# A change to a kernel

A Trainium2 kernel in Tile. Each change is traced through the code before it is run; then its result is given, and at the end why.

## The inputs

From the reference program:

~~~python
D_MODEL = 1024
BATCH = 1
SEQ = 512
DEPTH = 1
DEC_BATCH = 1
DEC_SEQ = 1024
PAST_LEN = 128
MLA_HEADS = 8
QK_NOPE = 128
QK_ROPE = 64
QK_HEAD = QK_NOPE + QK_ROPE
V_HEAD = 128
Q_LORA = 384
KV_LORA = 256
MLA_WIDTH = MLA_HEADS * V_HEAD
ROPE_THETA = 10000.0
Q_BLOCK = 128
SSM_EXPAND = 2
SSM_INNER = SSM_EXPAND * D_MODEL
SSM_HEADDIM = 64
SSM_HEADS = SSM_INNER // SSM_HEADDIM
SSM_GROUPS = 4
SSM_STATE = 128
SSM_CONV_DIM = SSM_INNER + 2 * SSM_GROUPS * SSM_STATE
CONV_WIDTH = 5
CHUNK = 128
EPS = 1e-6
IN_SIZES = (Q_LORA, KV_LORA, QK_ROPE, MLA_WIDTH,
            SSM_INNER, SSM_CONV_DIM, SSM_HEADS, SSM_HEADS,
            D_MODEL, D_MODEL)
N_IN = Q_LORA + KV_LORA + QK_ROPE + MLA_WIDTH + SSM_INNER + SSM_CONV_DIM + 2 * SSM_HEADS + 2 * D_MODEL
kernel_name = 'hybrid_mla_ssd_gated_encoder'
~~~

The reference program's inputs, by name, type and shape:

~~~text
x_prompt: float32 [1, 512, 1024]
x_sample: float32 [1, 1024, 1024]
c_prompt: float32 [1, 1024]
c_sample: float32 [1, 1024]
norm_g: float32 [1, 1024]
w_ada: float32 [1, 1024, 3072]
b_ada: float32 [1, 3072]
w_in: float32 [1, 1024, 8960]
q_a_norm: float32 [1, 384]
w_q_up: float32 [1, 384, 1536]
kv_a_norm: float32 [1, 256]
w_kv_up: float32 [1, 256, 2048]
q_norm: float32 [1, 192]
k_norm: float32 [1, 192]
w_proj_a: float32 [1, 1024, 1024]
conv_w: float32 [1, 5, 3072]
conv_b: float32 [1, 3072]
dt_bias_f: float32 [1, 32]
dt_bias_b: float32 [1, 32]
a_log_f: float32 [1, 32]
a_log_b: float32 [1, 32]
d_f: float32 [1, 32]
d_b: float32 [1, 32]
ssm_norm: float32 [1, 2048]
w_proj_b: float32 [1, 2048, 1024]
w_out: float32 [1, 1024, 1024]
~~~

## The kernel

This version passes the check below. Parts that the changes do not touch are left out, as marked.

~~~python
from itertools import chain
import numpy as np
import concourse.bass as bass
import concourse.tile as tile
from concourse import bacc as _bacc, mybir
from concourse.bass_utils import run_bass_kernel_spmd
F32 = mybir.dt.float32
F32R = mybir.dt.float32r
U8 = mybir.dt.uint8
AF = mybir.ActivationFunctionType
ALU = mybir.AluOpType
AX = mybir.AxisListType
PSUM = bass.MemoryType.PSUM
DRAM = bass.MemoryType.DRAM
P = 128
T = 1536
W = 512
NW = 3
DM = 1024
KD = 8
H = 8
NOPE = 128
ROPE = 64
QH = 192
G = 4
E = 8
HH = 2
PPB = 10
RP = 0
RM0, RM1 = 0.45, 0.45
LAG = 1
SBB = 2
GI = 2
STG, KRB = 3, 2
ASC = 0.85
PHB = 3
VLAG = 2
ABB = 4
HLEAD = 3
SLAG = 0
XPB = 1
T1B = 1
TMPB = 1
STB = 1
MODV = ["ABABABAB"] * 3
NV = (0, 1)
ORDER = "l0 n0 l1 n1 a0 l2 m00 m10 a1 n2 m01 m11 m20 m21"
POOLSUB = ()
HEAD = 0
PEND = 0
NSTEP = 2
EBB = 2
WV = "SAV"
SB0 = 1
XDP = (0, 0, 0, 0, 0)
COFF = 3
DOFF = 3
TH0, LT0, AL0 = 4, 3, 2
KSB, GTB = 2, 1
NCH = 12
EPS = 1e-6
SEQS = ((0, 512), (512, 1024))
COLS = {}
_off = 0
for _n, _c in (("norm_g", 8), ("b_ada", 24), ("q_a", 3), ("kv_a", 2), ("conv_b", 24), ("conv_w", 120),
               ("ssm_norm", 16), ("d_f", 16), ("d_b", 16), ("qn", 1), ("kn", 1)):
    COLS[_n] = (_off, _c)
    _off += _c
NCOLS = _off
BLK_KRDT = 5
BLK_GATE = 6
BLK_Z = 14
BLK_XS = 30
BLK_B = 46
BLK_C = 50
BLK_GA = 54
BLK_GB = 62
NBLK = 70
def _body(nc, tc, A, O):
    V, S, GP, PE = nc.vector, nc.scalar, nc.gpsimd, nc.tensor
    pools = []
    def pool(name, bufs=1, space=None, side="left"):
        cm = tc.tile_pool(name=name, bufs=bufs, side=side) if space is None else tc.tile_pool(name=name, bufs=bufs, space=space)
        p = cm.__enter__()
        pools.append((name, cm))
        return p
    def close(*names):
        for name in names:
            i = max(i for i, (n, _) in enumerate(pools) if n == name)
            pools.pop(i)[1].__exit__(None, None, None)
    def r32(ap):
        return ap.bitcast(F32)
    def sub(out, a, b):
        V.tensor_tensor(out, a, b, op=ALU.subtract)
    def mm3(out, ah, al, bh, bl, first, last):
        PE.matmul(out, lhsT=ah, rhs=bh, start=first, stop=False)
        PE.matmul(out, lhsT=ah, rhs=bl, start=False, stop=False)
        PE.matmul(out, lhsT=al, rhs=bh, start=False, stop=last)
    def rstd(out, ss, n):
        S.activation(out, ss, AF.Ln, bias=epsc, scale=1.0 / n)
        S.activation(out, out, AF.Exp, scale=-0.5)
    const = pool("const")
    dram = pool("dram", space=DRAM)
    cols = const.tile([P, NCOLS], F32, name="cols")
    nc.sync.dma_start(out=cols, in_=A["cols"])
    rows = const.tile([P, 256], F32, name="rows")
    nc.sync.dma_start(out=rows, in_=A["rows"].partition_broadcast(P))
    cmat = const.tile([P, 5, P], F32, name="cmat")
    nc.sync.dma_start(out=cmat, in_=A["cmat"])
    maskb = const.tile([P, P], U8, name="maskb")
    ident, triF, triB, selL, selF = (cmat[:, i, :] for i in range(5))
    V.tensor_scalar(maskb, triF, -1.0, 1.0, op0=ALU.mult, op1=ALU.add)
    ones = const.tile([P, P], F32, name="ones")
    V.memset(ones, 1.0)
    epsc = const.tile([P, 1], F32, name="epsc")
    V.memset(epsc, EPS)
    half = const.tile([P, 8], F32, name="half")
    V.memset(half, -0.5)
    def col(name, i=0, n=1):
        o = COLS[name][0] + i
        return cols[:, o:o + n]
    cT = const.tile([P, KD, 2], F32, name="cT")
    nc.sync.dma_start(out=cT, in_=A["cT"])
    sc = const.tile([P, KD, 2], F32, name="sc")
    V.tensor_scalar(cT, cT, 0.5, None, op0=ALU.mult)
    S.activation(sc, cT, AF.Tanh)
    V.scalar_tensor_tensor(sc, sc, 1.0, cT, op0=ALU.add, op1=ALU.mult)
    cwh = const.tile([P, 144], F32, name="cwh")
    V.tensor_scalar(cwh, cols[:, COLS["conv_b"][0]:COLS["conv_b"][0] + 144], 0.5, None, op0=ALU.mult)
    dsum = const.tile([P, 16], F32, name="dsum")
    V.tensor_tensor(dsum, col("d_f", 0, 16), col("d_b", 0, 16), op=ALU.add)
    gqk = const.tile([P, 1], F32, name="gqk")
    V.tensor_tensor(gqk, col("qn"), col("kn"), op=ALU.mult)
    mod = const.tile([P, 2, KD, 2], F32, name="mod")
    gate = const.tile([P, KD, 2], F32, name="gate")
    qcT = [[dram.tile([P, W], F32, name=f"qcT{i}_{w}") for w in range(NW)] for i in range(5)]
    qnT = [[dram.tile([P, W], F32, name=f"qnT{i}_{w}") for w in range(NW)] for i in range(5)]
    krD = dram.tile([P, NCH, ROPE], F32, name="krD")
    sgA = [[dram.tile([P, W], F32, name=f"sgA{i}_{w}") for w in range(NW)] for i in range(8)]
    tga = [[dram.tile([P, W], F32, name=f"tga{i}_{w}") for w in range(NW)] for i in range(8)]
    tgb = [[dram.tile([P, W], F32, name=f"tgb{i}_{w}") for w in range(NW)] for i in range(8)]
    rsD = [[dram.tile([W], F32, name=f"rsD{i}_{w}") for w in range(NW)] for i in range(8)]
    aT = [[dram.tile([P, W], F32, name=f"aT{i}_{w}") for w in range(NW)] for i in range(8)]
    yT = [[dram.tile([P, W], F32, name=f"yT{i}_{w}") for w in range(NW)] for i in range(16)]
    arD = [dram.tile([64, P], F32, name=f"arD{c}") for c in range(NCH)]
    dtD = dram.tile([P, 4, 2, G, NCH * E], F32, name="dtD")
    xbD = [[dram.tile([P, W + P], F32, name=f"xbD{g}_{c}") for c in range(NCH)] for g in range(G)]
    sbD = [[dram.tile([P, W], F32, name=f"sbD{g}_{c}") for c in range(NCH)] for g in range(G)]
    scH = const.tile([P, KD, 2], F32R, name="scH")
    scL = const.tile([P, KD, 2], F32R, name="scL")
    V.tensor_copy(scH, sc)
    sub(scL, sc, r32(scH))
    hp = pool("hT")
    hH = [hp.tile([P, KD, W], F32R, name=f"hH{w}") for w in range(NW)]
    hL = [hp.tile([P, KD, W], F32R, name=f"hL{w}") for w in range(NW)]
    wp = pool("wp")
    mmp = pool("mmp", bufs=3, space=PSUM)
    smp = pool("smp", bufs=3, space=PSUM)
    p0 = pool("p0")
    xts = []
    def load_x(w):
        xt = p0.tile([P, KD, W], F32, name="xt", bufs=3)
        for q in range(2):
            nc.sync.dma_start(out=xt[:, 4 * q:4 * q + 4, :], in_=A["xT"][w, :, 4 * q:4 * q + 4, :])
        xts.append(xt)
    def norm_x(w):
        xt = xts[w]
        ss = p0.tile([P, W], F32, name="ss", bufs=2)
        eng = V if w in NV else GP
        for k in range(KD):
            if k == 0:
                S.activation(ss, xt[:, k, :], AF.Square)
            else:
                sq = p0.tile([P, W], F32, name="sq", bufs=3)
                S.activation(sq, xt[:, k, :], AF.Square)
                eng.tensor_tensor(ss, ss, sq, op=ALU.add)
        ps = smp.tile([P, W], F32, name="sm")
        PE.matmul(ps, lhsT=ones, rhs=ss, start=True, stop=True)
        rs = p0.tile([P, W], F32, name="rs", bufs=1)
        rstd(rs, ps, DM)
        V.tensor_tensor(xt, xt, rs.unsqueeze(1).broadcast_to([P, KD, W]), op=ALU.mult)
    def ada(hf):
        pss = [mmp.tile([2, W], F32, name="mm") for _ in range(2)]
        for k in range(KD):
            for j in range(2):
                o = (8 * j + 4 * hf) * P
                wa = p0.tile([P, W], F32, name="wa", bufs=8)
                nc.sync.dma_start(out=wa, in_=A["w_ada"][k, :, o:o + W])
                PE.matmul(pss[j], lhsT=sc[:, k, :], rhs=wa, start=k == 0, stop=k == KD - 1)
        pt = smp.tile([P, 2, 4, 2], F32, name="sm")
        for j in range(2):
            row = p0.tile([P, W], F32, name="row", bufs=2)
            S.copy(row[:2], pss[j])
            for m in range(4):
                PE.transpose(out=pt[:, j, m, :], in_=row[:2, m * P:(m + 1) * P], identity=ident[:2, :2])
        kk = slice(4 * hf, 4 * hf + 4)
        b4 = lambda name, i: col(name, i + 4 * hf, 4).unsqueeze(2).broadcast_to([P, 4, 2])
        V.tensor_tensor(mod[:, 1, kk], pt[:, 1], b4("b_ada", 8), op=ALU.add)
        V.scalar_tensor_tensor(mod[:, 1, kk], mod[:, 1, kk], 1.0, b4("norm_g", 0), op0=ALU.add, op1=ALU.mult)
        V.tensor_tensor(mod[:, 0, kk], pt[:, 0], b4("b_ada", 0), op=ALU.add)
    def modulate(w, hf):
        xt = xts[w]
        s = 0 if w == 0 else 1
        for k in range(4 * hf, 4 * hf + 4):
            if MODV[w][k] == "A":
                S.activation(xt[:, k, :], xt[:, k, :], AF.Identity, bias=mod[:, 0, k, s:s + 1], scale=mod[:, 1, k, s:s + 1])
                V.tensor_copy(hH[w][:, k, :], xt[:, k, :])
            else:
                V.tensor_scalar(xt[:, k, :], xt[:, k, :], mod[:, 1, k, s:s + 1], mod[:, 0, k, s:s + 1], op0=ALU.mult, op1=ALU.add)
                S.copy(hH[w][:, k, :], xt[:, k, :])
            (GP if (w, k) in POOLSUB else V).tensor_tensor(hL[w][:, k, :], xt[:, k, :], r32(hH[w][:, k, :]), op=ALU.subtract)
    for op in ORDER.split():
        dict(l=load_x, n=norm_x, a=ada, m=modulate)[op[0]](*map(int, op[1:]))
    close("p0")
    yp = pool("yp", bufs=2, space=PSUM)
    p1 = pool("p1")
    pS = pool("pb", side="right")
    def wsplit(src):
        ws = wp.tile([P, 4, P], F32, name="ws", bufs=2)
        nc.sync.dma_start(out=ws, in_=src)
        a = wp.tile([P, 4, P], F32R, name="wh", bufs=3)
        b = wp.tile([P, 4, P], F32R, name="wl", bufs=3)
        S.copy(a, ws)
        sub(b, ws, r32(a))
        return a, b
    def wblock(blk):
        return zip(*(wsplit(A["w_in"][blk, hf]) for hf in range(2)))
    def gate_ada(q):
        ps = smp.tile([2, W], F32, name="sm")
        for k in range(KD):
            wa = p1.tile([P, W], F32, name="raw0", bufs=1)
            nc.sync.dma_start(out=wa, in_=A["w_ada"][k, :, 16 * P + q * W:16 * P + (q + 1) * W])
            hl = p1.tile([P, 2 * W], F32, name="raw1", bufs=1).bitcast(F32R)
            ah, al = hl[:, :W], hl[:, W:]
            S.copy(ah, wa)
            sub(al, wa, r32(ah))
            mm3(ps, scH[:, k, :], scL[:, k, :], ah, al, k == 0, k == KD - 1)
            yield
        row = tmp("ft")
        S.copy(row[:2], ps)
        pt = smp.tile([P, 4, 2], F32, name="sm")
        for m in range(4):
            PE.transpose(out=pt[:, m, :], in_=row[:2, m * P:(m + 1) * P], identity=ident[:2, :2])
        gt = gate[:, 4 * q:4 * q + 4, :]
        V.tensor_tensor(gt, pt, col("b_ada", 16 + 4 * q, 4).unsqueeze(2).broadcast_to([P, 4, 2]), op=ALU.add)
        V.tensor_scalar(gt, gt, 0.5, None, op0=ALU.mult)
    def inproj_steps(blk, evac):
        wh, wl = wblock(blk)
        for w in range(NW):
            ps = mmp.tile([P, W], F32, name="mm")
            for k in range(KD):
                mm3(ps, wh[k // 4][:, k % 4, :], wl[k // 4][:, k % 4, :], hH[w][:, k, :], hL[w][:, k, :], k == 0, k == KD - 1)
            evac(w, ps)
            yield
    def inproj(blk, evac):
        for _ in inproj_steps(blk, evac):
            pass
    def tmp(name="tmp"):
        return (pS if name == "tmp" else p1).tile([P, W], F32, name=name, bufs=TMPB if name == "tmp" else 2)
    def chtile():
        return p1.tile([P, T], F32, name="ch", bufs=6)
    def rms_cols(tiles, gains, n, w, dst):
        ws_ = slice(w * W, (w + 1) * W)
        ss = None
        for t in tiles:
            q = tmp("zt")
            S.activation(q, t[:, ws_], AF.Square)
            if ss is None:
                ss = q
            else:
                V.tensor_tensor(ss, ss, q, op=ALU.add)
        ps = smp.tile([P, W], F32, name="sm")
        PE.matmul(ps, lhsT=ones, rhs=ss, start=True, stop=True)
        rs = tmp("zt")
        rstd(rs, ps, n)
        for t, g, d in zip(tiles, gains, dst):
            V.scalar_tensor_tensor(t[:, ws_], t[:, ws_], g, rs, op0=ALU.mult, op1=ALU.mult)
            nc.sync.dma_start(out=d[w], in_=t[:, ws_])
    def norm_qc(w):
        for js, name in (((3, 4), "kv_a"), ((0, 1, 2), "q_a")):
            ss = p1.tile([P, 2 * W], F32, name="raw1", bufs=1)
            ts = [p1.tile([P, W], F32, name="raw0", bufs=1), ss[:, W:]] if len(js) == 2 else \
                 [tmp("ft"), tmp("ft"), p1.tile([P, W], F32, name="raw0", bufs=1)]
            ss = ss[:, :W]
            for i, j in enumerate(js):
                nc.sync.dma_start(out=ts[i], in_=qcT[j][w])
                if i == 0:
                    S.activation(ss, ts[i], AF.Square)
                else:
                    sq = smp.tile([P, W], F32, name="sm")
                    S.activation(sq, ts[i], AF.Square)
                    V.tensor_tensor(ss, ss, sq, op=ALU.add)
            yield
            ps = smp.tile([P, W], F32, name="sm")
            PE.matmul(ps, lhsT=ones, rhs=ss, start=True, stop=True)
            rstd(ss, ps, len(js) * P)
            for i, j in enumerate(js):
                V.scalar_tensor_tensor(ts[i], ts[i], col(name, i), ss, op0=ALU.mult, op1=ALU.mult)
                nc.sync.dma_start(out=qnT[j][w], in_=ts[i])
            yield
    def evsplit(hi, lo, src):
        S.copy(hi, src)
        sub(lo, src, r32(hi))
    def early():
        nonlocal p2c, qtab, krr, skr, wk0
        p2c = pool("p2c", side="right")
        qtab = p2c.tile([P, 8, 4, 32], F32, name="qtab")
        krr = p2c.tile([P, NCH, ROPE], F32, name="krr")
        skr = p2c.tile([P, NCH], F32, name="skr")
        ca, cb = chtile(), chtile()
        rope = ca[:, 0:512].rearrange("p (b t r) -> p b t r", b=8, t=2)
        nc.sync.dma_start(out=rope, in_=A["rope"])
        ktab = ca[:, 512:1536].rearrange("p (b t r) -> p b t r", b=8, t=4)
        for tab, ro in ((ktab, 192), (qtab, 128)):
            for j, (tr, g0) in enumerate(((0, 0), (0, 32), (1, 32), (1, 0))):
                V.scalar_tensor_tensor(tab[:, :, j, :], rope[:, :, tr, :], -1.0 if j == 2 else 1.0,
                                       rows[:, ro + g0:ro + g0 + 32].unsqueeze(1).broadcast_to([P, 8, 32]), op0=ALU.mult, op1=ALU.mult)
        kr = cb[:, 0:768].rearrange("p (b r) -> p b r", b=NCH)
        nc.sync.dma_start(out=kr, in_=krD)
        krt = cb[:, 768:1536].rearrange("p (b r) -> p b r", b=NCH)
        kra = p1.tile([P, 2 * W], F32, name="raw1", bufs=1)[:, 0:768].rearrange("p (b r) -> p b r", b=NCH)
        S.activation(krt, kr, AF.Square)
        V.tensor_reduce(skr, krt, axis=AX.X, op=ALU.add)
        for (o, n) in SEQS:
            b0, nb = o // P, n // P
            bb = slice(b0, b0 + nb)
            V.tensor_tensor(kra[:, bb, :], kr[:, bb, :], ktab[:, :nb, 0:2, :].rearrange("p b t r -> p b (t r)"), op=ALU.mult)
            V.tensor_tensor(krt[:, bb, 0:32], kr[:, bb, 32:64], ktab[:, :nb, 2, :], op=ALU.mult)
            V.tensor_tensor(krt[:, bb, 32:64], kr[:, bb, 0:32], ktab[:, :nb, 3, :], op=ALU.mult)
        V.tensor_tensor(krr, kra, krt, op=ALU.add)
        load_qc(0, 0)
        wk0 = kv_weights(p2c, 0)
    QC = {}
    def loadsplit(pl, srcs, w):
        n = 6 if pl is p3 else 1
        hi = pl.tile([P, 4, W], F32R, name="hi", bufs=n)
        lo = pl.tile([P, 4, W], F32R, name="lo", bufs=n)
        for j in range(4):
            sg = pl.tile([P, W], F32, name="sg", bufs=4 if pl is p3 else 2)
            nc.sync.dma_start(out=sg, in_=srcs[j][w])
            evsplit(hi[:, j, :], lo[:, j, :], sg)
        return hi, lo
    def wq(src):
        ws = p3w.tile([P, 4, P], F32, name="ws", bufs=2)
        nc.sync.dma_start(out=ws, in_=src)
        a = p3w.tile([P, 4, P], F32R, name="wh", bufs=3)
        b = p3w.tile([P, 4, P], F32R, name="wl", bufs=3)
        evsplit(a, b, ws)
        return a, b
    def stage(src, n=W):
        sg = p2c.tile([P, W], F32, name="stg", bufs=STG)
        nc.sync.dma_start(out=sg[:, :n], in_=src)
        return sg[:, :n]
    def kv_weights(pl, hd):
        wkh = pl.tile([P, 2, 256], F32R, name="wkh", bufs=1 if pl is p2c else 2)
        wkl = pl.tile([P, 2, 256], F32R, name="wkl", bufs=1 if pl is p2c else 2)
        for k in range(2):
            evsplit(wkh[:, k, :], wkl[:, k, :], stage(A["w_kv"][hd, k], 256))
        return wkh, wkl
    def load_qc(si, w):
        o, n = SEQS[si]
        pq = p2c if (si, w) != (1, 0) else p2
        qh = pq.tile([P, 5, W], F32R, name="qh", bufs=1)
        ql = pq.tile([P, 5, W], F32R, name="ql", bufs=1)
        for j in (3, 4, 0, 1, 2):
            evsplit(qh[:, j, :], ql[:, j, :], stage(qnT[j][o // W + w]))
        QC[si, w] = (qh, ql)
    p2c = qtab = krr = skr = p2 = spp = wk0 = p3 = p3w = None
    kd = chtile()
    inproj(BLK_KRDT, lambda w, ps: S.copy(kd[:, w * W:(w + 1) * W], ps))
    NDT = 2 * G * NCH * E
    ND = G * NCH * E
    c5 = lambda t: t.rearrange("p (d g c e) -> p d g c e", d=2, g=G, c=NCH)
    fl = lambda t: t.rearrange("p d g c e -> p (d g c e)")
    s0, s1, s2 = chtile(), chtile(), chtile()
    d0 = [chtile(), chtile()]
    kr = s2[:, :NDT].rearrange("p (c r) -> p c r", c=NCH)
    dtr = c5(s0[:, :NDT])
    dta = [c5(d0[i // 2][:, (i % 2) * NDT:(i % 2 + 1) * NDT]) for i in range(4)]
    for q in range(3):
        ps = smp.tile([P, 4, P], F32, name="sm")
        for i in range(4):
            c = q * 4 + i
            PE.transpose(out=ps[:, i, :], in_=kd[:, c * P:(c + 1) * P], identity=ident)
        S.copy(kr[:, q * 4:(q + 1) * 4, :], ps[:, :, 0:ROPE])
        for d in range(2):
            V.tensor_tensor(dtr[:, d, :, q * 4:(q + 1) * 4, :],
# ... lines 388 to 394 left out
    S.activation(u, u, AF.Exp, scale=-1.0)
    zz = s1[:, :NDT]
    V.tensor_scalar(zz, u, 2.0, None, op0=ALU.add)
    V.reciprocal(zz, zz)
    V.tensor_tensor(zz, zz, u, op=ALU.mult)
    z2 = u
    V.tensor_tensor(z2, zz, zz, op=ALU.mult)
# ... lines 402 to 405 left out
    V.scalar_tensor_tensor(pq, pq, 1.0, zz, op0=ALU.add, op1=ALU.mult)
    V.tensor_scalar(x, x, 0.0, None, op0=ALU.max)
    dt = fl(dta[0])
    V.scalar_tensor_tensor(dt, pq, 2.0, x, op0=ALU.mult, op1=ALU.add)
    ea = pS.tile([P, 2, P], F32, name="cu", bufs=2)[:, 0, 0:64]
# ... lines 411 to 417 left out
    for d, (tri, sel) in enumerate(((triF, selL), (triB, selF))):
        ps = smp.tile([P, ND], F32, name="sm")
        PE.matmul(ps, lhsT=tri, rhs=a[:, d].rearrange("p g c e -> p (g c e)"), start=True, stop=True)
        ac = dta[1][:, d].rearrange("p g c e -> p (g c e)")
        S.copy(ac, ps)
        pl = smp.tile([P, ND], F32, name="sm")
        PE.matmul(pl, lhsT=sel, rhs=ac, start=True, stop=True)
        dc = dta[2][:, d].rearrange("p g c e -> p (g c e)")
        V.tensor_tensor(dc, pl, ac, op=ALU.subtract)
        V.tensor_scalar(dc, dc, 0.0, None, op0=ALU.min)
# ... lines 428 to 436 left out
    for c in range(NCH):
        ps = smp.tile([64, P], F32, name="sm")
        PE.transpose(out=ps, in_=act[:, c, :], identity=ident)
        ar = pS.tile([P, 2, P], F32, name="cu", bufs=2)[0:64, 0]
        S.copy(ar, ps)
        nc.sync.dma_start(out=arD[c], in_=ar)
    def filler(kind, i):
        if kind == "qc":
            def ev(w, ps):
                t = tmp("ft")
                S.copy(t, ps)
                nc.sync.dma_start(out=qcT[i][w], in_=t)
            return inproj_steps(i, ev)
        elif kind == "gate":
            def ev(w, ps):
                t = tmp("ft")
                S.activation(t, ps, AF.Tanh, scale=0.5)
                V.scalar_tensor_tensor(t, t, 1.0, ps, op0=ALU.add, op1=ALU.mult)
                nc.sync.dma_start(out=sgA[i][w], in_=t)
            return inproj_steps(BLK_GATE + i, ev)
        else:
            dst = tga if kind == "ga" else tgb
            def ev(w, ps):
                t = tmp("ft")
                S.activation(t, ps, AF.Tanh, scale=0.5)
                nc.sync.dma_start(out=dst[i][w], in_=t)
            return inproj_steps((BLK_GA if kind == "ga" else BLK_GB) + i, ev)
    fillers = [("qc", i) for i in range(5)] + [(k, i) for k in ("gate", "ga", "gb") for i in range(8)]
    cuts = (0, 7, 14, 21, 27)
    def conv_block(blk, out):
        tix = blk - BLK_XS
        raw1 = None
        def ev(w, ps):
            nonlocal raw1
            if w == 0:
                raw = p1.tile([P, W], F32, name="raw0", bufs=1)
                S.copy(raw, ps)
                conv(raw, 0, 512)
            else:
                if w == 1:
                    raw1 = p1.tile([P, 2 * W], F32, name="raw1", bufs=1)
                S.copy(raw1[:, (w - 1) * W:w * W], ps)
                if w == 2:
                    conv(raw1, 512, 1024)
        def conv(raw, o, n):
            acc = out[:, o:o + n]
            S.activation(acc, raw, AF.Identity, bias=cwh[:, tix:tix + 1], scale=cwh[:, 24 + 48 + tix:24 + 48 + tix + 1])
            for k in (1, 3, 0, 4):
                d = k - 2
                lo, hi = max(0, -d), min(n, n - d)
                V.scalar_tensor_tensor(acc[:, lo:hi], raw[:, lo + d:hi + d], cwh[:, 24 + 24 * k + tix:24 + 24 * k + tix + 1],
                                       acc[:, lo:hi], op0=ALU.mult, op1=ALU.add)
            S.activation(raw, acc, AF.Tanh)
            V.scalar_tensor_tensor(acc, raw, 1.0, acc, op0=ALU.add, op1=ALU.mult)
        inproj(blk, ev)
    pending = []
    for g in range(G):
        Bt, Ct = chtile(), chtile()
        xs = [chtile() for _ in range(4)]
        conv_block(BLK_B + g, Bt)
        if PEND == 1:
            for f in pending:
                f()
            pending = []
        conv_block(BLK_C + g, Ct)
        for i in range(4):
            conv_block(BLK_XS + 4 * g + i, xs[i])
        dg = pS.tile([P, 4, 2, NCH, E], F32, name="dg", bufs=1)
        nc.sync.dma_start(out=dg.rearrange("p f d c e -> p f d (c e)"), in_=dtD[:, :, :, g, :])
        dt_, ac_, dd_, cd_ = (dg[:, i] for i in range(4))
        def tok(c, name, bufs):
            cs_ = slice(c * P, (c + 1) * P)
            px = smp.tile([P, W], F32, name="sm")
            for i in range(4):
                PE.transpose(out=px[:, i * P:(i + 1) * P], in_=xs[i][:, cs_], identity=ident)
            pb = smp.tile([P, P], F32, name="sm")
            PE.transpose(out=pb, in_=Bt[:, cs_], identity=ident)
            xb = pS.tile([P, W + P], F32, name=name, bufs=bufs)
            S.copy(xb[:, :W], px)
            S.copy(xb[:, W:], pb)
            return xb
        def weighted(px, d, c):
            xd = tmp()
            (GP if XDP[d] else V).tensor_tensor(xd.rearrange("p (e q) -> p e q", e=E), px.rearrange("p (e q) -> p e q", e=E),
                            dd_[:, d, c, :].unsqueeze(2).broadcast_to([P, E, 64]), op=ALU.mult)
            return xd
        def advance(st, ps, d, c, new):
            if st is None:
                S.copy(new, ps)
            else:
                (GP if XDP[2 + d] else V).tensor_tensor(new.rearrange("p (e q) -> p e q", e=E), st.rearrange("p (e q) -> p e q", e=E),
                                cd_[:, d, c, :].unsqueeze(2).broadcast_to([P, E, 64]), op=ALU.mult)
                V.tensor_tensor(new, new, ps, op=ALU.add)
            return new
        def prepass(o, n):
            c0, c1 = o // P, (o + n) // P
            st = None
            for c in range(c1 - 1, c0, -1):
                xb = tok(c, "xp", XPB)
                nc.sync.dma_start(out=xbD[g][c], in_=xb)
                xd = weighted(xb[:, :W], 1, c)
                ps = smp.tile([P, W], F32, name="sm")
                PE.matmul(ps, lhsT=xb[:, W:], rhs=xd, start=True, stop=True)
                st = advance(st, ps, 1, c, p1.tile([P, W], F32, name="raw0", bufs=1) if st is None else st)
                nc.sync.dma_start(out=sbD[g][c - 1], in_=st)
                yield
        def mainpass(o, n):
# ... lines 544 to 546 left out
            def head(c):
# ... lines 548 to 550 left out
                else:
                    xb = pS.tile([P, W + P], F32, name="xb", bufs=2)
# ... lines 553 to 555 left out
                if c < c1 - 1:
                    sb = pS.tile([P, W], F32, name="sb", bufs=SBB)
                    nc.sync.dma_start(out=sb, in_=sbD[g][c])
                pc = smp.tile([P, P], F32, name="sm")
                PE.matmul(pc, lhsT=Bt[:, cs_], rhs=Ct[:, cs_], start=True, stop=True)
                cu = pS.tile([P, 2, P], F32, name="cu", bufs=2)
# ... lines 562 to 564 left out
            def decays(c):
                eb = {}
                for d in [0] * (c > c0) + [1] * (c < c1 - 1):
                    eb[d] = pS.tile([P, 4, P], F32, name="eb", bufs=EBB)
                    r0 = 32 * d + 8 * g
                    for j in range(2):
                        nc.sync.dma_start(out=eb[d][j * 64:j * 64 + 64],
                                          in_=arD[c][r0:r0 + 8, :].rearrange("(i j) l -> j i l", j=2)[j].partition_broadcast(64))
                    S.activation(eb[d], eb[d], AF.Exp)
                stt[c]["eb"] = eb
            def carried(c):
                cs_ = slice(c * P, (c + 1) * P)
                eb = stt[c]["eb"]
                for d in sorted(eb):
                    st = stt[c]["sb" if d else "sf"]
                    ps = smp.tile([P, 4, P], F32, name="sm")
                    for i in range(4):
                        PE.matmul(ps[:, i, :], lhsT=st[:, i * P:(i + 1) * P], rhs=Ct[:, cs_], start=True, stop=True)
                    V.tensor_tensor(eb[d], eb[d], ps, op=ALU.mult)
                if len(eb) == 2:
                    (GP if XDP[4] else V).tensor_tensor(eb[1], eb[1], eb[0], op=ALU.add)
                stt[c]["off"] = eb[max(eb)]
            def state(c):
                stt[c]["sf"] = sf[0]
                if c < c1 - 1:
                    xd = weighted(stt[c]["xt"], 0, c)
                    ps = smp.tile([P, W], F32, name="sm")
                    PE.matmul(ps, lhsT=stt[c]["bt"], rhs=xd, start=True, stop=True)
                    sf[0] = advance(sf[0], ps, 0, c, pS.tile([P, W], F32, name="stf", bufs=2))
            def weights(c, u):
                cu = stt[c]["cu"]
                e0 = u * HH
                ab = pS.tile([P, 2, HH, P], F32, name="ab", bufs=ABB)
# ... lines 598 to 602 left out
                wt = pS.tile([P, HH, P], F32, name="wt", bufs=LAG + 2)
                t1 = pS.tile([P, HH, P], F32, name="t1", bufs=T1B)
# ... lines 605 to 618 left out
                        (GP if WV[2] == "P" else V).scalar_tensor_tensor(wt[:, e], cu[:, 0, :], dt_[:, 0, c, e0 + e:e0 + e + 1], t1[:, e], op0=ALU.mult, op1=ALU.add)
                else:
                    (GP if WV[2] == "P" else V).tensor_tensor(wt, wt, t1, op=ALU.add)
# ... lines 622 to 625 left out
            def products(c, u):
                e0 = u * HH
                wt = stt.pop((c, u))
                if u == 0:
                    stt[c]["py"] = yp.tile([P, 4, P], F32, name="py")
                py = stt[c]["py"]
                for e in range(e0, e0 + HH):
                    j = e % 2
                    PE.matmul(py[j * 64:j * 64 + 64, e // 2, :], lhsT=stt[c]["xt"][:, e * 64:e * 64 + 64], rhs=wt[:, e - e0, :], start=True, stop=True)
            def tail(c):
                cs_ = slice(c * P, (c + 1) * P)
                off = stt[c]["off"]
                V.tensor_tensor(off, off, stt[c]["py"], op=ALU.add)
                for i in range(4):
                    V.scalar_tensor_tensor(xs[i][:, cs_], xs[i][:, cs_], dsum[:, 4 * g + i:4 * g + i + 1], off[:, i, :],
                                           op0=ALU.mult, op1=ALU.add)
# ... lines 642 to 664 left out
        def filling():
            for i in range(cuts[g], cuts[g + 1]):
                yield from filler(*fillers[i])
        fill = filling()
        due = 0.0
        def feed(n):
            nonlocal due
            due += n
            while due >= 1:
                due -= 1
                next(fill, None)
        for _ in prepass(*SEQS[0]):
            feed(RP)
        pre = prepass(*SEQS[1])
        for i, _ in enumerate(mainpass(*SEQS[0])):
            if i % 2:
                next(pre, None)
            feed(RM0)
        for _ in pre:
            pass
        for _ in mainpass(*SEQS[1]):
            feed(RM1)
        for _ in fill:
            pass
        if g == G - 1:
            close("pb")
            early()
        beside = gate_ada(g) if g < 2 else chain(*(norm_qc(w) for w in range(NW))) if g == 2 else iter(())
        for i in range(4):
            def zev(w, ps, i=i):
                ws_ = slice(w * W, (w + 1) * W)
                t = tmp("zt")
                S.activation(t, ps, AF.Tanh, scale=0.5)
                V.scalar_tensor_tensor(t, t, 1.0, ps, op0=ALU.add, op1=ALU.mult)
                V.scalar_tensor_tensor(xs[i][:, ws_], t, 0.5, xs[i][:, ws_], op0=ALU.mult, op1=ALU.mult)
            for _ in inproj_steps(BLK_Z + 4 * g + i, zev):
                for _ in range(NSTEP if g == 2 else 1):
                    next(beside, None)
        for w in range(NW):
            pending.append(lambda xs=xs, g=g, w=w: rms_cols(xs, [col("ssm_norm", 4 * g + i) for i in range(4)], 512, w, yT[4 * g:4 * g + 4]))
        if PEND == 0 or g == G - 1:
            for f in pending:
                f()
            pending = []
    for f in fillers[cuts[G]:]:
        for _ in filler(*f):
            pass
    close("p1", "yp", "smp", "mmp", "wp", "hT")
    spp = pool("spp", bufs=5, space=PSUM)
    tpp = pool("tpp", bufs=2, space=PSUM)
    pop = pool("pop", bufs=1, space=PSUM)
    p2 = pool("p2")
    def merge(*lists):
        out = []
        for r, l in enumerate(lists):
            scale, l = l if isinstance(l, tuple) else (1.0, l)
            out += [((i + 0.5) / len(l) * scale, r, i, f) for i, f in enumerate(l)]
        for _, _, _, f in sorted(out, key=lambda x: x[:3]):
            f()
    QR, KV, PT, GT = {}, {}, {}, {}
    def q_raw(si, pr, w):
        st = {}
        def start():
            if w == 0:
                wqh = p2.tile([P, 3, 384], F32R, name="wqh", bufs=1)
                wql = p2.tile([P, 3, 384], F32R, name="wql", bufs=1)
                for k in range(3):
                    evsplit(wqh[:, k, :], wql[:, k, :], stage(A["w_q"][pr, k], 384))
                QR[si, pr, "w"] = (wqh, wql)
            st["ssq"] = p2.tile([P, 4, 2], F32, name="ssq", bufs=2)
            st["qrw"] = p2.tile([P, 4, 2, P], F32, name="qrw", bufs=2)
            st["qrr"] = p2.tile([P, 4, 2, P], F32, name="qrr", bufs=2)
            st["qy"] = p2.tile([P, 4, 2, ROPE], F32, name="qy", bufs=1)
            st["qx"] = p2.tile([P, 4, 2, ROPE], F32, name="qx", bufs=1)
        def block(b):
# ... lines 740 to 742 left out
            ps = spp.tile([P, W], F32, name="sp")
# ... lines 744 to 746 left out
            sq = p2.tile([P, 2, QH], F32, name="sq", bufs=2)
# ... lines 748 to 756 left out
        def finish():
            for d in range(2):
                GP.tensor_tensor(st["qrr"].rearrange("p b h d -> p (b h) d")[:, :, 64 * d:64 * d + 64],
                                 st["qy"].rearrange("p b h r -> p (b h) r"), st["qx"].rearrange("p b h r -> p (b h) r"), op=ALU.add)
            rq = p2.tile([P, 4, 2], F32, name="rq", bufs=4)
            rqn = p2.tile([P, 4, 2], F32, name="rqn", bufs=4)
            V.tensor_scalar(st["ssq"], st["ssq"], QH * EPS, None, op0=ALU.add)
            GP.tensor_tensor(rq, st["ssq"], half[:, 0:8].rearrange("p (b h) -> p b h", h=2), op=ALU.pow)
            V.tensor_scalar(rqn, rq, -1.0, None, op0=ALU.mult)
            QR[si, pr, w] = (st["qrw"], st["qrr"], rq, rqn)
        return [start] + [lambda b=b: block(b) for b in range(4)] + [finish]
    def kv_prep(si, hd):
# ... lines 769 to 771 left out
        def weights():
            wk["w"] = wk0 if (si, hd) == (0, 0) else kv_weights(p2, hd)
        th.append(weights)
        for w in range(n // W):
            st = {}
            def half_window(w, b2, st):
                wkh, wkl = wk["w"]
                qh, ql = QC[si, w]
                if b2 == 0:
                    st["vh"] = p2.tile([P, 4, P], F32R, name="vh", bufs=4)
                    st["vl"] = p2.tile([P, 4, P], F32R, name="vl", bufs=4)
                    st["ssk"] = p2.tile([P, 4], F32, name="ssk", bufs=2)
                    st["krw"] = p2.tile([P, 4, P], F32, name="krw", bufs=KRB)
                ps = spp.tile([P, 2, 256], F32, name="sp")
# ... lines 786 to 791 left out
                sq = p2.tile([P, 2, QH], F32, name="sq", bufs=2)
# ... lines 793 to 796 left out
            def scale(w, st):
                rk = p2.tile([P, 4], F32, name="rk", bufs=2)
                bw = slice(o // P + w * 4, o // P + w * 4 + 4)
                V.tensor_tensor(st["ssk"], st["ssk"], skr[:, bw], op=ALU.add)
                V.tensor_scalar(st["ssk"], st["ssk"], 1.0 / QH, EPS, op0=ALU.mult, op1=ALU.add)
                GP.tensor_tensor(rk, st["ssk"], half[:, 0:4], op=ALU.pow)
                rkb = rk.unsqueeze(2).broadcast_to([P, 4, P])
                GP.tensor_tensor(st["krw"], st["krw"], rkb, op=ALU.mult)
                st["ks"] = p2.tile([P, 4, P], F32, name="ks", bufs=KSB)
                for d in range(2):
                    GP.tensor_tensor(st["ks"][:, :, 64 * d:64 * d + 64], krr[:, bw], rk.unsqueeze(2).broadcast_to([P, 4, ROPE]), op=ALU.mult)
            def turn_n(w, st):
                kh = p2.tile([P, W], F32R, name="kh", bufs=4)
                kl = p2.tile([P, W], F32R, name="kl", bufs=4)
                pn = spp.tile([P, W], F32, name="sp")
                for b in range(4):
                    PE.transpose(out=pn[:, b * P:(b + 1) * P], in_=st["krw"][:, b], identity=ident)
                evsplit(kh, kl, pn)
                st["k"] = (kh, kl)
            def turn_r(w, st):
                kx = p2.tile([P, W], F32R, name="kx", bufs=4)
                pk = spp.tile([P, W], F32, name="sp")
                for b in range(4):
                    PE.transpose(out=pk[:, b * P:(b + 1) * P], in_=st["ks"][:, b], identity=ident)
                S.copy(kx, pk)
                sub(kx[64:128], pk[64:128], r32(kx[64:128]))
                KV[si, hd, w] = (*st["k"], kx, st["vh"], st["vl"])
# ... lines 824 to 826 left out
    def scores(u):
# ... lines 828 to 832 left out
        def turn_n():
            qrw, qrr, rq, rqn = QR[si, hd // 2, w]
            nh = p2.tile([P, W], F32R, name="nh", bufs=2)
            nl = p2.tile([P, W], F32R, name="nl", bufs=2)
            pn = spp.tile([P, W], F32, name="sp")
            for b in range(4):
                PE.transpose(out=pn[:, b * P:(b + 1) * P], in_=qrw[:, b, h], identity=ident)
            S.activation(nh, pn, AF.Copy, scale=gqk)
            V.scalar_tensor_tensor(nl, pn, gqk, r32(nh), op0=ALU.mult, op1=ALU.subtract)
            st["n"] = (nh, nl)
        def turn_r():
            qrw, qrr, rq, rqn = QR[si, hd // 2, w]
            xh = p2.tile([P, W], F32R, name="xh", bufs=2)
            xl = p2.tile([64, W], F32R, name="xl", bufs=2)
            pk = spp.tile([P, W], F32, name="sp")
            for b in range(4):
                PE.transpose(out=pk[:, b * P:(b + 1) * P], in_=qrr[:, b, h], identity=ident)
            S.copy(xh, pk)
            sub(xl, pk[0:64], r32(xh[0:64]))
            st["x"] = (xh, xl)
            PT[u] = []
            st["su"] = p2.tile([P, nw, 4], F32, name="su", bufs=4)
        def block(b):
# ... lines 856 to 858 left out
            sm = p2.tile([P, 8], F32, name="smx", bufs=8)
            sps = []
            for k in range(nw):
                out = spp.tile([P, W], F32, name="sp")
# ... lines 863 to 874 left out
            pp = [p2.tile([P, W], F32, name="pp", bufs=PPB) for _ in range(nw)]
# ... lines 876 to 878 left out
        def gates():
# ... lines 880 to 883 left out
            pt = spp.tile([4, P], F32, name="sp")
            PE.transpose(out=pt, in_=su[:, 0], identity=ident)
            rt = p2.tile([4, P], F32, name="rt", bufs=2)
            S.copy(rt, pt)
            nc.sync.dma_start(out=rsD[hd][o // W + w].rearrange("(b q) -> b q", b=4), in_=rt)
            rb = p2.tile([P, W], F32, name="rb", bufs=1)
            nc.sync.dma_start(out=rb, in_=rsD[hd][o // W + w].partition_broadcast(P))
            gt = p2.tile([P, W], F32, name="gt", bufs=GTB)
# ... lines 892 to 896 left out
    def values(u):
# ... lines 898 to 901 left out
        def turn(sbk):
            tp = tpp.tile([P, W], F32, name="tp")
            for b in range(4):
                PE.transpose(out=tp[:, b * P:(b + 1) * P], in_=PT[u][b][sbk // 4][:, sbk % 4 * P:(sbk % 4 + 1) * P], identity=ident)
            ph = p2.tile([P, W], F32R, name="ph", bufs=PHB)
            pl = p2.tile([P, W], F32R, name="pl", bufs=PHB)
            evsplit(ph, pl, tp)
            st[sbk] = (ph, pl)
        def block(sbk):
            if sbk == 0:
                st["po"] = pop.tile([P, W], F32, name="po")
            vh, vl = KV[si, hd, sbk // 4][3:]
            mm3(st["po"], vh[:, sbk % 4, :], vl[:, sbk % 4, :], *st[sbk], sbk == 0, sbk == nb - 1)
            if sbk == nb - 1:
                gt = GT.pop(u)
                V.scalar_tensor_tensor(gt, st["po"], 0.5, gt, op0=ALU.mult, op1=ALU.mult)
                nc.sync.dma_start(out=aT[hd][o // W + w], in_=gt)
# ... lines 919 to 930 left out
    def prep(i, *fs):
        extra[max(i, first)][0] += fs
# ... lines 933 to 981 left out
    mmp = pool("mm3", bufs=6, space=PSUM)
    p3 = pool("p3")
    acc = [p3.tile([P, KD, W], F32, name=f"acc{w}") for w in range(NW)]
    def product(ps, ws, ys, ks):
        for k in ks:
            (wh, wl), (yh, yl) = ws[k // 4], ys[k // 4]
            mm3(ps, wh[:, k % 4, :], wl[:, k % 4, :], yh[:, k % 4, :], yl[:, k % 4, :], k == ks[0], k == ks[-1])
    ys = [y0]
    for sweep in ((0,), (1, 2)):
        for m in range(8):
            ww = wq(A["w_pb"][0, m]) if sweep[0] or m else w0
            for w in sweep:
                ps = mmp.tile([P, W], F32, name="mm")
# ... lines 995 to 998 left out
    for kq in range(1, 4):
        ys = [loadsplit(p3, yT[4 * kq:4 * kq + 4], w) for w in range(NW)]
        for m in range(8):
            ww = wq(A["w_pb"][kq, m])
            for w in range(NW):
                ps = mmp.tile([P, W], F32, name="mm")
                product(ps, [ww], [ys[w]], range(4))
                V.tensor_tensor(acc[w][:, m, :], acc[w][:, m, :], ps, op=ALU.add)
                if kq == 3:
                    t = p3.tile([P, W], F32, name="tg", bufs=4)
                    nc.sync.dma_start(out=t, in_=tgb[m][w])
                    V.scalar_tensor_tensor(acc[w][:, m, :], t, 1.0, acc[w][:, m, :], op0=ALU.add, op1=ALU.mult)
    for kq in range(2):
        ys = [loadsplit(p3, aT[4 * kq:4 * kq + 4], w) for w in range(NW)]
        for m in range(8):
            ww = wq(A["w_pa"][kq, m])
            for w in range(NW):
                ps = mmp.tile([P, W], F32, name="mm")
                product(ps, [ww], [ys[w]], range(4))
                t = p3.tile([P, W], F32, name="tg", bufs=4)
# ... lines 1019 to 1022 left out
    for w in range(NW):
        for q in range(2):
            hi = p3.tile([P, 4, W], F32R, name="hi", bufs=6)
            lo = p3.tile([P, 4, W], F32R, name="lo", bufs=6)
# ... lines 1027 to 1029 left out
    for m in range(8):
        ww = [wq(A["w_out"][q, m]) for q in range(2)]
        for w in range(NW):
            s = 0 if w == 0 else 1
            ps = mmp.tile([P, W], F32, name="mm")
            product(ps, ww, mg[2 * w:2 * w + 2], range(8))
            t = p3.tile([P, W], F32, name="tg", bufs=4)
# ... lines 1037 to 1040 left out
def _rope_tables():
    half = ROPE // 2
    inv = np.exp(np.float32(-np.log(10000.0)) * np.arange(half, dtype=np.float32) / np.float32(half)).astype(np.float32)
    ang = np.arange(1024, dtype=np.float32)[:, None] * inv[None, :]
    t = np.stack([np.cos(ang), np.sin(ang)], 1).astype(np.float32)
    return np.ascontiguousarray(t.reshape(8, P, 2, half).transpose(1, 0, 2, 3))
def _constants():
    i = np.arange(P)
    ident = np.eye(P, dtype=np.float32)
    triF = (i[:, None] <= i[None, :]).astype(np.float32)
    triB = (i[:, None] >= i[None, :]).astype(np.float32)
    selL = np.zeros((P, P), np.float32)
    selL[P - 1] = 1.0
    selF = np.zeros((P, P), np.float32)
    selF[0] = 1.0
    cmat = np.ascontiguousarray(np.stack([ident, triF, triB, selL, selF], 1))
    return cmat, _rope_tables()
def _layout(d):
    d = {k: np.asarray(v) for k, v in d.items()}
    col = lambda v: v.reshape(-1, P).T
# ... lines 1061 to 1069 left out
    xT = x.T.reshape(KD, P, NW, W).transpose(2, 1, 0, 3)
# ... lines 1071 to 1075 left out
    w_in = order.reshape(2, 4, P, NBLK, P).transpose(3, 0, 2, 1, 4)
# ... lines 1077 to 1084 left out
def kernel(**inputs):
    arrays = _layout(inputs)
    nc = _bacc.Bacc("TRN2", target_bir_lowering=False, num_devices=1)
    A = {k: nc.dram_tensor(k, v.shape, mybir.dt.from_np(v.dtype), kind="ExternalInput").ap() for k, v in arrays.items()}
    O = {"oT": nc.dram_tensor("oT", (NW, 8, P, W), F32, kind="ExternalOutput").ap()}
    with tile.TileContext(nc) as tc:
        _body(nc, tc, A, O)
    if not nc.is_finalized():
        nc.finalize()
    r = run_bass_kernel_spmd(nc, [arrays], core_ids=[0])
    y = r.results[0]["oT"].transpose(0, 3, 1, 2).reshape(T, DM)
    return (np.ascontiguousarray(y[:512])[None], np.ascontiguousarray(y[512:])[None])
~~~

## The check

Each version is built for the chip and then run in the instruction-level simulator with its race detector on. The run must end, and the outputs must be finite and agree with the reference within bounds. A version can fail by a data race, a semaphore race, a deadlock, NaN or inf, wrong values, a read of memory that it has not written, or a refusal by the build. The simulator fills memory that was never written with NaN and refuses most reads of bytes that still belong to an earlier tile. Tile gives a tile its slot at its first write; tiles of one tag take their slots in the order in which the code first writes them, while other ready work may be reordered; a deadlock over slots is found when the kernel is built.

## Change 1, to the kernel above

~~~diff
--- before.py
+++ after.py
@@ -44,7 +44,7 @@
 STB = 1
 MODV = ["ABABABAB"] * 3
 NV = (0, 1)
-ORDER = "l0 n0 l1 n1 a0 l2 m00 m10 a1 n2 m01 m11 m20 m21"
+ORDER = "l0 a0 n0 l1 m00 a1 n1 w l2 m01 m10 b00 b10 m11 n2 b01 b11 m20 m21 b02 b12"
 POOLSUB = ()
 HEAD = 0
 PEND = 0
@@ -156,6 +156,8 @@
     wp = pool("wp")
     mmp = pool("mmp", bufs=3, space=PSUM)
     smp = pool("smp", bufs=3, space=PSUM)
+    pre0 = pool("pre")
+    kd = pre0.tile([P, T], F32, name="kd", bufs=1)
     p0 = pool("p0")
     xts = []
     def load_x(w):
@@ -189,7 +191,7 @@
                 PE.matmul(pss[j], lhsT=sc[:, k, :], rhs=wa, start=k == 0, stop=k == KD - 1)
         pt = smp.tile([P, 2, 4, 2], F32, name="sm")
         for j in range(2):
-            row = p0.tile([P, W], F32, name="row", bufs=2)
+            row = p0.tile([P, W], F32, name="row", bufs=1)
             S.copy(row[:2], pss[j])
             for m in range(4):
                 PE.transpose(out=pt[:, j, m, :], in_=row[:2, m * P:(m + 1) * P], identity=ident[:2, :2])
@@ -209,12 +211,6 @@
                 V.tensor_scalar(xt[:, k, :], xt[:, k, :], mod[:, 1, k, s:s + 1], mod[:, 0, k, s:s + 1], op0=ALU.mult, op1=ALU.add)
                 S.copy(hH[w][:, k, :], xt[:, k, :])
             (GP if (w, k) in POOLSUB else V).tensor_tensor(hL[w][:, k, :], xt[:, k, :], r32(hH[w][:, k, :]), op=ALU.subtract)
-    for op in ORDER.split():
-        dict(l=load_x, n=norm_x, a=ada, m=modulate)[op[0]](*map(int, op[1:]))
-    close("p0")
-    yp = pool("yp", bufs=2, space=PSUM)
-    p1 = pool("p1")
-    pS = pool("pb", side="right")
     def wsplit(src):
         ws = wp.tile([P, 4, P], F32, name="ws", bufs=2)
         nc.sync.dma_start(out=ws, in_=src)
@@ -223,6 +219,36 @@
         S.copy(a, ws)
         sub(b, ws, r32(a))
         return a, b
+    wA = wB = None
+    def ahead():
+        nonlocal wA, wB
+        wA = list(zip(*(wsplit(A["w_in"][BLK_KRDT, hf]) for hf in range(2))))
+        wB = []
+        for hf in range(2):
+            ws = wp.tile([P, 4, P], F32, name="ws", bufs=2)
+            nc.sync.dma_start(out=ws, in_=A["w_in"][0, hf])
+            a, b = (p0.tile([P, W], F32, name="wa", bufs=8).bitcast(F32R).rearrange("p (k c) -> p k c", k=4) for _ in range(2))
+            S.copy(a, ws)
+            sub(b, ws, r32(a))
+            wB.append((a, b))
+        wB = list(zip(*wB))
+    def begin(q, w):
+        wh, wl = (wA, wB)[q]
+        ps = mmp.tile([P, W], F32, name="mm")
+        for k in range(KD):
+            mm3(ps, wh[k // 4][:, k % 4, :], wl[k // 4][:, k % 4, :], hH[w][:, k, :], hL[w][:, k, :], k == 0, k == KD - 1)
+        if q == 0:
+            S.copy(kd[:, w * W:(w + 1) * W], ps)
+        else:
+            t = pre0.tile([P, W], F32, name="ft", bufs=2)
+            S.copy(t, ps)
+            nc.sync.dma_start(out=qcT[0][w], in_=t)
+    for op in ORDER.split():
+        dict(l=load_x, n=norm_x, a=ada, m=modulate, w=ahead, b=begin)[op[0]](*map(int, op[1:]))
+    close("p0")
+    yp = pool("yp", bufs=2, space=PSUM)
+    p1 = pool("p1")
+    pS = pool("pb", side="right")
     def wblock(blk):
         return zip(*(wsplit(A["w_in"][blk, hf]) for hf in range(2)))
     def gate_ada(q):
@@ -256,19 +282,12 @@
         for _ in inproj_steps(blk, evac):
             pass
     def tmp(name="tmp"):
-        return (pS if name == "tmp" else p1).tile([P, W], F32, name=name, bufs=TMPB if name == "tmp" else 2)
+        return dict(tmp=pS, ft=pre0).get(name, p1).tile([P, W], F32, name=name, bufs=TMPB if name == "tmp" else 2)
+    free = [kd]
     def chtile():
-        return p1.tile([P, T], F32, name="ch", bufs=6)
-    def rms_cols(tiles, gains, n, w, dst):
+        return free.pop() if free else p1.tile([P, T], F32, name="ch", bufs=5)
+    def rms_cols(tiles, gains, ss, n, w, dst):
         ws_ = slice(w * W, (w + 1) * W)
-        ss = None
-        for t in tiles:
-            q = tmp("zt")
-            S.activation(q, t[:, ws_], AF.Square)
-            if ss is None:
-                ss = q
-            else:
-                V.tensor_tensor(ss, ss, q, op=ALU.add)
         ps = smp.tile([P, W], F32, name="sm")
         PE.matmul(ps, lhsT=ones, rhs=ss, start=True, stop=True)
         rs = tmp("zt")
@@ -366,12 +385,11 @@
             evsplit(qh[:, j, :], ql[:, j, :], stage(qnT[j][o // W + w]))
         QC[si, w] = (qh, ql)
     p2c = qtab = krr = skr = p2 = spp = wk0 = p3 = p3w = None
-    kd = chtile()
-    inproj(BLK_KRDT, lambda w, ps: S.copy(kd[:, w * W:(w + 1) * W], ps))
     NDT = 2 * G * NCH * E
     ND = G * NCH * E
     c5 = lambda t: t.rearrange("p (d g c e) -> p d g c e", d=2, g=G, c=NCH)
     fl = lambda t: t.rearrange("p d g c e -> p (d g c e)")
+    free.clear()
     s0, s1, s2 = chtile(), chtile(), chtile()
     d0 = [chtile(), chtile()]
     kr = s2[:, :NDT].rearrange("p (c r) -> p c r", c=NCH)
@@ -462,7 +480,7 @@
                 nc.sync.dma_start(out=dst[i][w], in_=t)
             return inproj_steps((BLK_GA if kind == "ga" else BLK_GB) + i, ev)
     fillers = [("qc", i) for i in range(5)] + [(k, i) for k in ("gate", "ga", "gb") for i in range(8)]
-    cuts = (0, 7, 14, 21, 27)
+    cuts = (1, 7, 14, 21, 27)
     def conv_block(blk, out):
         tix = blk - BLK_XS
         raw1 = None
@@ -491,6 +509,7 @@
         inproj(blk, ev)
     pending = []
     for g in range(G):
+        free.append(kd)
         Bt, Ct = chtile(), chtile()
         xs = [chtile() for _ in range(4)]
         conv_block(BLK_B + g, Bt)
@@ -690,18 +709,28 @@
             close("pb")
             early()
         beside = gate_ada(g) if g < 2 else chain(*(norm_qc(w) for w in range(NW))) if g == 2 else iter(())
+        if g == G - 1:
+            t = p1.tile([P, 2 * W], F32, name="raw1", bufs=1)
+            ss = [t[:, :W], t[:, W:], p1.tile([P, W], F32, name="raw0", bufs=1)]
+        else:
+            ss = [pS.tile([P, 4, P], F32, name="eb", bufs=EBB).rearrange("p i l -> p (i l)") for _ in range(2)] + \
+                 [pS.tile([P, W], F32, name="sb", bufs=SBB)]
         for i in range(4):
-            def zev(w, ps, i=i):
+            def zev(w, ps, i=i, xs=xs, ss=ss):
                 ws_ = slice(w * W, (w + 1) * W)
                 t = tmp("zt")
                 S.activation(t, ps, AF.Tanh, scale=0.5)
                 V.scalar_tensor_tensor(t, t, 1.0, ps, op0=ALU.add, op1=ALU.mult)
                 V.scalar_tensor_tensor(xs[i][:, ws_], t, 0.5, xs[i][:, ws_], op0=ALU.mult, op1=ALU.mult)
+                q = tmp("zt") if i else ss[w]
+                S.activation(q, xs[i][:, ws_], AF.Square)
+                if i:
+                    V.tensor_tensor(ss[w], ss[w], q, op=ALU.add)
             for _ in inproj_steps(BLK_Z + 4 * g + i, zev):
                 for _ in range(NSTEP if g == 2 else 1):
                     next(beside, None)
         for w in range(NW):
-            pending.append(lambda xs=xs, g=g, w=w: rms_cols(xs, [col("ssm_norm", 4 * g + i) for i in range(4)], 512, w, yT[4 * g:4 * g + 4]))
+            pending.append(lambda xs=xs, g=g, w=w, ss=ss: rms_cols(xs, [col("ssm_norm", 4 * g + i) for i in range(4)], ss[w], 512, w, yT[4 * g:4 * g + 4]))
         if PEND == 0 or g == G - 1:
             for f in pending:
                 f()
@@ -709,7 +738,7 @@
     for f in fillers[cuts[G]:]:
         for _ in filler(*f):
             pass
-    close("p1", "yp", "smp", "mmp", "wp", "hT")
+    close("p1", "pre", "yp", "smp", "mmp", "wp", "hT")
     spp = pool("spp", bufs=5, space=PSUM)
     tpp = pool("tpp", bufs=2, space=PSUM)
     pop = pool("pop", bufs=1, space=PSUM)
~~~

### Trace

1. The diff, hunk by hunk.
- `ORDER` is rewritten and gains `w` and `b` ops.
- New pool `pre` holds `kd` ([P, 1536] F32, 6 KiB).
- `row` goes from 2 bufs to 1.
- The `ORDER` loop moves below `wsplit`; `ahead` and `begin` are added, using tags `ws`, `wh`, `wl`, `wa`, `mm` and `ft`.
- `tmp("ft")` now draws from `pre0`.
- `chtile` pops from `free`, else uses `ch` with 5 bufs instead of 6. `rms_cols` receives `ss`.
- The `kd` projection at `BLK_KRDT` goes, and `free.clear()` is added.
- `cuts` starts at 1.
- Each group does `free.append(kd)`.
- `ss` comes from `eb`/`sb` for g<3 and from `raw1`/`raw0` for g=3. `zev` squares and sums into it.
- `close` gains `"pre"`.

2. Order of the opening. `a0` writes `mod` for k 0..3, then `m00` reads it; `a1` writes k 4..7 before `m01`. `n0`, `n1` and `n2` each precede their modulate. `b00` and `b10` follow `m00 m01`; `b01` and `b11` follow `m10 m11`; `b02` and `b12` follow `m20 m21`. So every `hH[w]`, `hL[w]` is written before it is read. For `w`, `op[1:]` is empty, so `ahead()` takes no argument. It runs before the first `b`.

3. Operands of `begin`. `wA` takes two `wh` and two `wl` slots of three. `wB` takes four of the eight `wa` slots after both `ada` calls have issued their readers. Each is 512 floats, viewed as 4x128 F32R and written by `S.copy` and `sub` with F32R outputs. `list(zip(*wB))` gives `((a0,a1),(b0,b1))`, which fits `wh[k // 4][:, k % 4, :]`. The output is one `mm` bank. Legal for TensorE, closed.

4. Does the opening fit? Peak per partition while `p0` is open:
- const: 928+1024+2560+128+512+32+32+64+64+576+64+32+128+64+64+64 = 6336.
- hT: 6 x 16384 = 98304.
- wp: 4096+6144+6144 = 16384.
- pre: 6144+4096 = 10240.
- p0: `xt` 49152, `ss` 4096, `sq` 6144, `rs` 2048, `wa` 16384, `row` 2048 = 79872.

The sum is 211136. The Trainium skill's SBUF page gives about 208 KiB usable. It fits by about 1,700 bytes. Later, `pre` adds 10240 while p1 loses one `ch` (6144) and two `ft` (4096): no change.

5. Who writes `qcT[0]`? Filler 0 is dropped by `cuts[0] = 1`, and `begin(1, w)` with `A["w_in"][0, hf]` sends it for w = 0, 1, 2. `norm_qc` at g=2 reads it afterwards. All 15 `qcT` windows have a writer.

6. `kd` before the groups. `begin(0, w)` fills columns 0..1535 in three parts. `free.clear()` removes it from the list, so `s0, s1, s2` and `d0` take the five `ch` slots and `kd` stays intact for the transposes. Closed by that line.

7. Groups 0 to 2. `free.append(kd)`, then `Bt` pops `kd`; `Ct` and four `xs` take the five `ch` slots. For g=0 they follow the five table tiles. `kd` is the same tile rewritten, so its earlier readers are tracked accesses. Each later group needs the old `xs` released, which happens after the DMAs of `rms_cols`; with `PEND = 0` these are issued in the same group.

8. Sums for g<3. `ss` holds two `eb` slots and one `sb`. The previous `eb` and `sb` tiles have their last readers in the mainpass, which has been traced in full. In `zev` i=0 the Square writes `ss[w]`, and i=1..3 add a `zt` tile; `zt` has two slots and `t` ends before the adding does. `rms_cols` reads the sum of four squares, then the next group reuses the tags. `gate_ada` and `norm_qc` use `raw0`/`raw1`, which do not collide with this `ss`. Closed.

9. Group 3: how many `ch` tiles are live at `early()`? `Bt` is `kd`, and `free` is now empty. The five `ch` slots hold `Ct, xs0, xs1, xs2, xs3`. Then `ca, cb = chtile(), chtile()` finds `free` empty and asks for two `ch` tiles. The old code had six slots, `Bt` and `Ct` both finished, so two were available. Here `kd` is idle but nothing puts it back in the list before `early()`.

10. Which slots can `ca` and `cb` get? `ca`, first written by the `rope` DMA, takes the slot of `Ct`, whose last reader is in the mainpass. `cb`, first written by `nc.sync.dma_start(out=kr, in_=krD)`, needs another. `ca` cannot supply it: `ktab` lives in `ca` and is read together with `kr`. So `cb` waits for an `xs` tile. Each `xs[i]` is still to be rewritten by `zev` and read by `rms_cols`, whose DMA out is its last access.

11. Could the z blocks run ahead, freeing `xs` while `cb` waits? Under the old code's `zt`-only sums this might have been possible. The new sums at g=3 use `t = p1.tile([P, 2 * W], F32, name="raw1", bufs=1)`. The tag has one slot. Its previous tile is `kra` in `early()`, first written by `V.tensor_tensor(kra[:, bb, :], kr[:, bb, :], ...)`. Tiles of one tag are first written in code order, so `kra` comes before `t`.

12. The cycle: `kra` needs `kr` in `cb`; `cb` needs an `xs` slot; that slot needs `rms_cols` to finish; `rms_cols(w=0)` multiplies `ones` by `ss[0]`, in `t`; `t` needs the `raw1` slot after `kra` has been read by `V.tensor_tensor(krr, kra, krt, ...)`. For any `xs[i]`, windows 0 and 1 both use `t`, so no `xs` tile escapes. Reordering of ready work cannot break it, since no member becomes ready.

13. Remaining place: `close("p1", "pre", ...)` unwinds in stack order, `pre` having been opened after `smp` and below p1. It closes cleanly. Parts of head and mainpass are left out, but they are unchanged and end before `early()`.

14. Weighing. The opening fits narrowly and its data flow holds. The slot cycle around `cb`, `xs` and `raw1` at g=3 exists on every schedule, and would be found while the kernel is built. The forecast is a deadlock over slots.

Verdict before the run: it deadlocks (chance of passing: 4 in 100).

### Result

The version deadlocked.

~~~text
DeadlockException: Deadlock detected!
Tile ch_13505 (needed by I-13515, InstDMACopy from kernel.py::338) is waiting for a slot of tag 'ch' (without tag= or offset=, a tile's tag is its name) of pool 'p1' (bufs=5); all of that tag's slots are held by ch_10863, ch_10864, ch_10865, ch_10866, ch_13504.
Tile stg_14403 (needed by I-14404, InstDMACopy from kernel.py::371) is waiting for a slot of tag 'stg' (without tag= or offset=, a tile's tag is its name) of pool 'p2c' (bufs=3); all of that tag's slots are held by stg_14288, stg_14292, stg_14296.
Tile zt_13763 (needed by I-13764, InstActivation from kernel.py::722) is waiting for a slot of tag 'zt' (without tag= or offset=, a tile's tag is its name) of pool 'p1' (bufs=2); all of that tag's slots are held by zt_13703, zt_13735.
Tile wh_13886 (needed by I-13888, InstTensorCopy from kernel.py::219) is waiting for a slot of tag 'wh' (without tag= or offset=, a tile's tag is its name) of pool 'wp' (bufs=3); all of that tag's slots are held by wh_13772, wh_13778, wh_13880.
Tile ws_14031 (needed by I-14032, InstDMACopy from kernel.py::216) is waiting for a slot of tag 'ws' (without tag= or offset=, a tile's tag is its name) of pool 'wp' (bufs=2); all of that tag's slots are held by ws_13884, ws_14025.
Tile mm_13846 (needed by I-13847, InstMatmult from kernel.py::96) is waiting for a slot of tag 'mm' (without tag= or offset=, a tile's tag is its name) of pool 'mmp' (bufs=3); all of that tag's slots are held by mm_13738, mm_13782, mm_13814.
If the tiles on a line above must be live at the same time, raise bufs= for their tag or give some of them another tag.
  line 1119, in kernel: with tile.TileContext(nc) as tc:
~~~

## Trying a fix

Steps 9 to 12 found it: ch_13505 is `cb`, wanted by the DMA I-13515; ch_13504 is `ca`, and ch_10863 to ch_10866 are the four `xs`, filling bufs=5. A sixth buffer is needed; idle `kd` supplies it without more memory.

~~~diff
--- before.py
+++ after.py
@@ -708,4 +708,5 @@
         if g == G - 1:
             close("pb")
+            free.append(kd)
             early()
         beside = gate_ada(g) if g < 2 else chain(*(norm_qc(w) for w in range(NW))) if g == 2 else iter(())
~~~

`ca` now pops `kd`, whose reads as group 3's `Bt` end in the mainpass, and `cb` takes the slot of `Ct`. `kra` can then be written and read, which releases `raw1` for the new sums. `pre` stays open past `early()`, so no space total changes. The remaining risk is a fault that the deadlock hid, in the late sums, the closing of `pre` or the attention part; that seems small. Chance of passing: 90 in 100.

The patched version passed the check.

The run confirms that handing `kd` back before `early()` cures the slot cycle and that no further fault fails this check; the patched version was not run on a chip. It adds no more order than needed and keeps every part of the change, including five `ch` slots and the sums in `raw1`. The forecast's statement that `Bt`'s reads end in the mainpass rests partly on left-out lines.

## Why change 1 failed

The deciding rule, from the message and the check's description: a tile waits until a slot of its tag is released, and tiles of one tag are first written in code order. The earlier kernel was protected by its sixth `ch` slot; its `rms_cols` sums, kept in `zt`, did not use `raw1`.

On a chip. The build stops while the instructions are being ordered, so no program exists and nothing reaches a chip.

On a chip. The build stops while the instructions are being ordered, so no program exists and nothing reaches a chip.

The trace in hindsight. The forecast was right, and steps 9 to 12 decided it. The byte sum of step 4 recounts to 211136, with about 1,700 left, and the build stopped on slots rather than space. The patched version passed, so the opening fits and the trace missed no second fault that the check could see.

Step 13 is false in "unwinds in stack order": `yp` was opened after `pre` yet is closed after it. The SBUF pools (`p1`, `pre`, `wp`, `hT`) unwind so among themselves, and so do the PSUM pools (`yp`, `smp`, `mmp`).

Step 11's remark that under `zt`-only sums running ahead "might have been possible" is a guess. Step 8's view of `eb` and `sb`, and step 10's last reader of `Ct`, rest partly on left-out mainpass lines.

To carry over. When a change lowers a tag's bufs and replaces the lost slot with a hand-kept spare tile, count at every later request which slots are still live and whether the spare has been put back. Then check whether the release waited for depends on a slot, of any tag, that comes free only after that very request is served; here it was the one slot of `raw1`.
